# A change to a kernel

A Trainium2 kernel in Tile. Each change is traced through the code before it is run; then its result is given, and at the end why.

## The inputs

From the reference program:

~~~python
D_MODEL = 1024
BATCH = 1
SEQ = 1024
DEPTH = 2
GRID_W = 64
CTX_LEN = 256
N_EVEN = (DEPTH + 1) // 2
N_ODD = DEPTH // 2
EPS = 1e-6
ROPE_HEAD_DIM = 64
ROPE_FREQS = ROPE_HEAD_DIM // 4
ROPE_BASE = 10000.0
SC_WIDTH = D_MODEL // 2
DA_HEADS = 4
DA_HEAD_DIM = ROPE_HEAD_DIM
DA_V_DIM = 2 * DA_HEAD_DIM
DA_QK_WIDTH = DA_HEADS * 2 * DA_HEAD_DIM
DA_WIDTH = DA_HEADS * DA_V_DIM
Q_BLOCK = 128
EVEN_SPLITS = (SC_WIDTH, 2 * SC_WIDTH, 3 * SC_WIDTH, 3 * SC_WIDTH + DA_QK_WIDTH, 3 * SC_WIDTH + 2 * DA_QK_WIDTH)
EVEN_IN = 3 * SC_WIDTH + 2 * DA_QK_WIDTH + DA_WIDTH
EVEN_OUT = SC_WIDTH + DA_WIDTH
POOL_WINDOWS = (2, 4, 8, 16)
POOL_RADII = tuple(w // 2 for w in POOL_WINDOWS)
POOL_GROUPS = 4
POOL_WIDTH = D_MODEL // 2
POOL_GROUP_DIM = POOL_WIDTH // POOL_GROUPS
RET_HEADS = 4
RET_QK_DIM = ROPE_HEAD_DIM
RET_V_DIM = 2 * RET_QK_DIM
RET_QK_WIDTH = RET_HEADS * RET_QK_DIM
RET_WIDTH = RET_HEADS * RET_V_DIM
RET_CHUNK = 128
ODD_OUT = POOL_WIDTH + RET_WIDTH
~~~

The reference program's inputs, by name, type and shape:

~~~text
x: float32 [1, 1024, 1024]
c: float32 [1, 1024]
ctx: float32 [1, 256, 1024]
c_ctx: float32 [1024]
mod_w: float32 [2, 1024, 6144]
mod_b: float32 [2, 6144]
norm1_g: float32 [2, 1024]
norm2_g: float32 [2, 1024]
ev_w_in: float32 [1, 1024, 3072]
ev_w_out: float32 [1, 1024, 1024]
sc_conv_w: float32 [1, 3, 512]
da_q_norm: float32 [1, 64]
da_k_norm: float32 [1, 64]
da_lq1: float32 [1, 64]
da_lk1: float32 [1, 64]
da_lq2: float32 [1, 64]
da_lk2: float32 [1, 64]
da_subln_g: float32 [1, 128]
od_w_in: float32 [1, 1024, 2048]
od_w_out: float32 [1, 1024, 1024]
pool_w: float32 [1, 4, 128, 128]
pool_scale: float32 [1, 512]
ret_decay_f: float32 [1, 4]
ret_decay_b: float32 [1, 4]
ret_gn_g: float32 [1, 128]
ffn_w_up: float32 [2, 1024, 5632]
ffn_conv_w: float32 [2, 3, 2816]
ffn_conv_b: float32 [2, 2816]
ffn_w_down: float32 [2, 2816, 1024]
~~~

## The kernel

This version passes the check below. Parts that the changes do not touch are left out, as marked.

~~~python
from contextlib import ExitStack, nullcontext
from functools import partial
import numpy as np
import concourse.bass as bass
import concourse.tile as tile
from concourse import mybir
F32 = mybir.dt.float32
F32R = mybir.dt.float32r
AF = mybir.ActivationFunctionType
ALU = mybir.AluOpType
AX = mybir.AxisListType
PSUM = bass.MemoryType.PSUM
DRAM = bass.MemoryType.DRAM
P = 128
D = 1024
SEQ = 1024
CTX = 256
TOT = SEQ + CTX
GRID_W = 64
FF = 2816
NF = FF // P
EPS = 1e-6
LAM0 = 0.2
RC = 256
_VECS = [("n1g0", 8), ("n2g0", 8), ("n1g1", 8), ("n2g1", 8), ("modb0", 48), ("modb1", 48), ("scw", 12),
         ("fcw0", 66), ("fcw1", 66), ("fcb0", 22), ("fcb1", 22), ("subg", 1), ("gng", 1), ("psc", 4),
         ("dcol", 4), ("drep", 8)]
VOFF = {}
_o = 0
for _n, _c in _VECS:
    VOFF[_n] = (_o, _c)
    _o += _c
NV = _o
PLAIN = 2
PRE = 3
FEAT = (("g", 0), ("p", 3), ("g", 1), ("p", 2), ("g", 2), ("p", 1), ("p", 0), ("g", 3))
RFILL = [2, 3, 4, 5, 5, 6, 7, 7, 8, 9, 9, 10, 11, 12, 13, 14, 15, 15, 16]
GAHEAD = 3
XLOAD = (1, 2, 3, 4, 6, 8, 10, 12)
NORM0 = (67, 70)
DOWN = ((1, 0, 0), (5, 1, 4), (6, 1, 0), (3, 1, 0), (7, 1, 4), (2, 0, 0), (4, 0, 4))
MODT = 4
MOD0 = "VTVVTVVTVTVVTVVT"
class Pool:
    def __init__(self, pool, tags):
        self.pool, self.tags = pool, tags
    def tile(self, shape, dt, tag=None, name=None, bufs=None):
        tag, bufs = self.tags.get(tag, (tag, bufs))
        return self.pool.tile(shape, dt, tag=tag, name=name, bufs=bufs)
def drain(gen):
    for _ in gen:
        pass
def pace(gen, i, n, total):
    for _ in range((i + 1) * total // n - i * total // n):
        next(gen, None)
def weave(*gens):
    live = [[g, n, 0] for g, n in gens]
    while live:
        e = min(live, key=lambda e: (e[2] + 0.5) / e[1])
        if next(e[0], StopIteration) is StopIteration:
            live.remove(e)
        e[2] += 1
class WStream:
    def __init__(self, nc, pool, units, ahead):
        self.nc, self.pool, self.units, self.ahead = nc, pool, units, ahead
        self.out, self.emitted, self.i = [], 0, 0
    def load(self, u, raw=None):
        if raw is None:
            raw = self.pool.tile([P, 1024], F32, tag="wr", name="wr", bufs=2)
        o = raw if len(u.shape) == 2 else raw.rearrange("p (a b) -> p a b", a=u.shape[1])
        self.last = self.nc.sync.dma_start(o, u)
        return raw
    def split(self, raw, eng):
        n = raw.shape[1]
        hi = self.pool.tile([P, 1024], F32R, tag="wh", name="wh", bufs=5)[:, :n]
        self.nc.scalar.copy(hi, raw)
        lo = self.pool.tile([P, 1024], F32R, tag="wl", name="wl", bufs=5)[:, :n]
        eng.tensor_tensor(lo, raw, hi.bitcast(F32), op=ALU.subtract)
        return hi, lo
    def _emit(self):
        nc, u = self.nc, self.units[self.emitted]
        if callable(u):
            self.out.append(u())
        else:
            self.out.append(self.split(self.load(u), nc.vector))
        self.emitted += 1
    def prefetch(self):
        while self.emitted < min(len(self.units), self.i + 1 + self.ahead):
            self._emit()
    def get(self):
        self.prefetch()
        r = self.out[self.i]
        self.out[self.i] = None
        self.i += 1
        return r
class Net:
    def __init__(self, nc, tc, ctx, I, O):
        self.nc, self.tc, self.ctx, self.I, self.O = nc, tc, ctx, I, O
        self.const = ctx.enter_context(tc.tile_pool(name="const", bufs=1))
        self.ring = ctx.enter_context(tc.tile_pool(name="ring", bufs=2))
        self.tmp = Pool(ctx.enter_context(tc.tile_pool(name="tmp", bufs=1)), {"t2k": ("t2k", 4)})
        self.dram = ctx.enter_context(tc.tile_pool(name="dram", bufs=1, space=DRAM))
        c = self.const
        self.ccol = c.tile([P, 8, 2], F32, name="ccol")
        nc.sync.dma_start(self.ccol, I["ccol"])
        self.vec = c.tile([P, NV], F32, name="vec")
        nc.scalar.dma_start(self.vec, I["vec"])
        self.ident = c.tile([P, P], F32, name="ident")
        nc.scalar.dma_start(self.ident, I["ident"])
        self.ones = c.tile([P, 1], F32, name="ones")
        nc.vector.memset(self.ones, 1.0)
        self.mhalf = c.tile([P, 8], F32, name="mhalf")
        nc.vector.memset(self.mhalf, -0.5)
        dt = lambda n, s: self.dram.tile(s, F32, name=n)
# ... lines 115 to 123 left out
        self.v2D = dt("v2D", [TOT, 512])
        self.sgD = dt("sgD", [512, SEQ])
        self.pvD = dt("pvD", [512, SEQ])
        self.mix2 = dt("mix2", [D, SEQ])
# ... lines 128 to 141 left out
    def ffn_plan(G):
        plan, due = [], None
        for f0 in range(0, NF, G):
            n = min(G, NF - f0)
            for f in range(f0, f0 + n):
                plan.append(("u", f, 1))
                if due is not None:
                    plan.append(due)
                    due = None
            due = ("d", f0, n)
        return plan + [due]
    def _ffn_units(self, units, L, G):
        up, dn = self.I[f"w_up{L}"], self.I[f"w_dn{L}"]
        for kind, f, n in self.ffn_plan(G):
            units.extend([up[f, 0], up[f, 1]] if kind == "u" else [dn[f + j] for j in range(n)])
    def _lat_units(self, units, L):
        up, dn = self.I[f"w_up{L}"], self.I[f"w_dn{L}"]
        units.extend([up[f, i] for f in range(PLAIN) for i in range(2)])
        first = range(PLAIN, PLAIN + PRE)
        units.extend([partial(self.up_unit, up, f, 0) for f in first])
        units.extend([partial(self.up_unit, up, f, i, i == 1) for f in first for i in range(1, 4)])
        units.extend([partial(self.up_unit, up, f, i) for f in range(PLAIN + PRE, NF) for i in range(4)])
        units.extend([partial(self.down_unit, dn, p, f) for p, _, _ in DOWN for f in range(0, NF // 2, 2)])
    def v(self, name, i=0, n=1):
        o = VOFF[name][0] + i
        return self.vec[:, o:o + n]
    def mm3(self, out, L, R, first, last, chained=False):
        mm = partial(self.nc.tensor.matmul, skip_group_check=True) if chained else self.nc.tensor.matmul
        mm(out, L[0], R[0], start=first, stop=False)
        mm(out, L[0], R[1], start=False, stop=False)
        self.last_mm = mm(out, L[1], R[0], start=False, stop=last)
    def gemm(self, out, W, hs, T, rot=0):
        hs = hs[rot:] + hs[:rot]
        wh = W[0].rearrange("p (k m) -> p k m", k=8)
        wl = W[1].rearrange("p (k m) -> p k m", k=8)
        for k in range(8):
            self.mm3(out, (wh[:, k, :], wl[:, k, :]), (hs[k][:, 0, :T], hs[k][:, 1, :T]), k == 0, k == 7)
    def gemm_tok(self, out, W, hs, o):
        for k in range(8):
            wh, wl = (a.rearrange("p (k n) -> p k n", k=2)[:, k % 2, :] for a in W[k // 2])
            self.mm3(out, (hs[k][:, 0, o:o + P], hs[k][:, 1, o:o + P]), (wh, wl), k == 0, k == 7)
    def mod_start(self, hp, psA, first):
        nc, tc, I = self.nc, self.tc, self.I
        c = self.const
        self.silc = c.tile([P, 8, 2], F32, name="silc")
        nc.scalar.activation(self.silc, self.ccol, AF.Silu)
        self.modA = c.tile([P, 16, 2], F32, name="modA")
        self.modB = c.tile([P, 32, 2], F32, name="modB")
        self.modC = c.tile([P, 48, 4], F32, name="modC")
        self.modD = c.tile([P, 16, 4], F32, name="modD")
        gs = c.tile([P, 8, 2], F32, name="gsA")
        self.gs = {(0, 1, v): gs[:, :, v] for v in range(2)}
        self.last_mm = None
        crow = self.crow = self.bgp.tile([P, 2, 1024], F32, name="crow")
        for v in range(2):
            for h in range(2):
                rb = psA.tile([P, 512], F32, tag="tp", name="crb")
# ... lines 199 to 203 left out
        with tc.tile_pool(name="ms", bufs=1) as ms:
            nt = 0
            for i in range(16):
                k, mt = i // 2, i // 2 + i % 2 * 8
                w = hp.tile([P, 1024], F32, tag="h", name="msw")
                e = MOD0[i]
                if e == "T":
                    nc.sync.dma_start(w, I["mod0k"][nt])
                    nt += 1
                    ps = psA.tile([P, 512], F32, tag="tp", name="msps")[:, :2]
# ... lines 214 to 229 left out
    def matvec(self, w, nv, dst, pool):
        for v in range(nv):
            j = pool.tile([P, 1024], F32, tag="mbj", name="mbj", bufs=1)
            self.nc.vector.scalar_tensor_tensor(j, in0=w, scalar=1.0, in1=self.crow[:, v, :], op0=ALU.mult,
                                                op1=ALU.mult, accum_out=dst(v))
    def gscale(self, gname, sc):
        t = self.const.tile([P, 8], F32, name=f"gs{len(self.gs)}")
        self.nc.vector.scalar_tensor_tensor(t, in0=sc, scalar=1.0, in1=self.v(gname, 0, 8), op0=ALU.add, op1=ALU.mult)
        return t
    def mod_rest0(self):
        nc, I, bgp = self.nc, self.I, self.bgw
        for mt in range(32):
            w = bgp.tile([P, 1024], F32, tag="mbw", name="mbw", bufs=2)
            with self.tc.issue_after(self.ws.last.ins):
                nc.sync.dma_start(w, I["mod0T"][16 + mt])
            self.matvec(w, 2, lambda v: self.modB[:, mt, v:v + 1], bgp)
            yield
        mb = self.v("modb0", 16, 32)
        nc.vector.tensor_tensor(self.modB, self.modB, mb.unsqueeze(2).broadcast_to([P, 32, 2]), op=ALU.add)
        for v in range(2):
            self.gs[(0, 2, v)] = self.gscale("n2g0", self.modB[:, 16:24, v])
# ... lines 251 to 280 left out
    def mod_piece(self, w, c, d):
        self.nc.vector.scalar_tensor_tensor(w, in0=w, scalar=1.0, in1=c, op0=ALU.mult, op1=ALU.mult, accum_out=d)
    def rstd(self, st, n, scale, bias, tmp):
        nc = self.nc
        vv = tmp.tile([P, 8], F32, tag="sm", name="vv", bufs=8)[:, :n]
        nc.vector.tensor_scalar(vv, st, scale, bias, op0=ALU.mult, op1=ALU.add)
        r = tmp.tile([P, 8], F32, tag="sm", name="rr", bufs=8)[:, :n]
        self.last_pow = nc.gpsimd.tensor_tensor(r, vv, self.mhalf[:, :n], op=ALU.pow)
        return r
    def in_order(self):
        return self.tc.issue_after(self.last_mm.ins) if self.last_mm else nullcontext()
    def colsum(self, st, sq, n):
        with self.in_order():
            for j in range(n):
                self.nc.tensor.matmul(st[:, j:j + 1], sq[:, j * P:(j + 1) * P], self.ones, start=True, stop=True)
    def bcast(self, rb, r, n):
        with self.in_order():
            for j in range(n):
                self.nc.tensor.transpose(rb[:, j * P:(j + 1) * P], r[:, j:j + 1].broadcast_to([P, P]), self.ident)
    def norm(self, xk, T, gs, sh, alloc, tmp, ps, hs, fast=False, keep=None, late=False, on_pe=False):
# ... lines 301 to 303 left out
        if on_pe:
            st = ps.tile([P, 512], F32, tag="st", name="st", bufs=1)
        for k in range(8):
            s = tmp.tile([P, 512], F32, tag="t2k", name="sq")[:, :T]
            nc.scalar.activation(s, xk(k), AF.Square)
            if on_pe:
                for j in range(n):
                    nc.tensor.matmul(st[:, j:j + 1], s[:, j * P:(j + 1) * P], self.ones, start=k == j == 0, stop=k == 7,
                                     skip_group_check=True)
                continue
# ... lines 314 to 318 left out
        if not on_pe:
# ... lines 320 to 322 left out
            st = ps.tile([P, 512], F32, tag="st", name="st", bufs=1)
            self.colsum(st, acc[0], n)
        r = self.rstd(st[:, :n], n, 1.0 / D, EPS, tmp)
        yield
        gs = gs() if callable(gs) else gs
        rb = ps.tile([P, 512], F32, tag="tp", name="rb")
        self.bcast(rb, r, n)
        for k in range(8):
            t = keep(k) if keep else tmp.tile([P, 512], F32, tag="t2k", name="nt")[:, :T]
# ... lines 332 to 343 left out
    def rope(self, src, A, B, tmp):
        nc = self.nc
        m1 = tmp.tile([P, 512], F32, tag="qr", name="m1")
# ... lines 347 to 349 left out
        m2 = tmp.tile([P, 512], F32, tag="t2k", name="m2")
# ... lines 351 to 356 left out
    def rope_tabs(self, qp):
        nc, I = self.nc, self.I
        cosF = qp.tile([P, 8, 64], F32, name="cosF")
        sinS = qp.tile([P, 8, 64], F32, name="sinS")
        nc.scalar.dma_start(cosF, I["cosF"])
        nc.scalar.dma_start(sinS, I["sinS"])
        return cosF, sinS
    def ev_in(self):
        nc, tc, I = self.nc, self.tc, self.I
        with ExitStack() as s0:
            hp = s0.enter_context(tc.tile_pool(name="hp", bufs=16, reuse_waits="tile"))
            self.bgp = s0.enter_context(tc.tile_pool(name="bgp", bufs=1, reuse_waits="tile"))
            ps = s0.enter_context(tc.tile_pool(name="psA", bufs=2, space=PSUM, reuse_waits="tile"))
            alloc = lambda: hp.tile([P, 2, 512], F32R, tag="h", name="h")
            allocc = lambda: hp.tile([P, 2, CTX], F32R, tag="hc", name="hc", bufs=8)
            hs = {c: [] for c in range(3)}
            chunks = ((2, 256, 1), (0, 512, 0), (1, 512, 0))
            with tc.tile_pool(name="xp", bufs=4, reuse_waits="tile") as xp:
                tl, nm = {}, {}
                def load(c, T):
                    src = I["ctxT"] if c == 2 else I["xT"][c]
                    tl[c] = []
                    for q in range(4):
                        t = xp.tile([P, 2, 512], F32, tag="xr", name="xr", bufs=8)
                        nc.sync.dma_start(t[:, :, :T], src[:, q * 2:(q + 1) * 2, :])
                        tl[c].append(t)
# ... lines 383 to 399 left out
            self.bgw = s0.enter_context(tc.tile_pool(name="bgw", bufs=1, reuse_waits="tile"))
            with tc.tile_pool(name="qkp", bufs=1, reuse_waits="tile") as qp:
                self.ev_qkv(qp, ps, hs)
            with tc.tile_pool(name="gp", bufs=1, reuse_waits="tile") as gp:
                weave((self.ev_gates(gp, ps, hs), 36), (self.mod_rest0(), 32), (self.att_ctx(gp, ps), 30))
    def ev_qkv(self, qp, ps, hs):
        nc, I = self.nc, self.I
        cosF, sinS = self.rope_tabs(qp)
        qkg = qp.tile([P, 4, 64], F32, name="qkg")
# ... lines 409 to 411 left out
        for n, i in (("q", 0), ("k", 2)):
            A = qp.tile([P, 8, 64], F32, name=f"A{n}")
            B = qp.tile([P, 8, 64], F32, name=f"B{n}")
# ... lines 415 to 419 left out
        for proj in ("v", "k", "q"):
            W = [self.ws.get() for _ in range(4)]
            for tt in (8, 9, 0, 1, 2, 3, 4, 5, 6, 7):
                c, o = (2, (tt - 8) * P) if tt >= 8 else (tt // 4, (tt % 4) * P)
                pt = ps.tile([P, 512], F32, tag="mm", name="pt", bufs=5)
                self.gemm_tok(pt, W, hs[c], o)
                if len(late) > 1 or (late and proj == "v"):
                    late.pop(0)()
                if proj == "v":
                    vt = tmp.tile([P, 512], F32, tag="t2k", name="vt")
# ... lines 430 to 437 left out
    def qk_post(self, pt, AB, gain, tt, tmp):
        nc = self.nc
        g3 = lambda a: a.rearrange("p (g d) -> p g d", g=8)
        sq = tmp.tile([P, 512], F32, tag="t2k", name="qsq")
        nc.scalar.activation(sq, pt, AF.Square)
        ss = tmp.tile([P, 8], F32, tag="sm", name="ss", bufs=8)
        nc.vector.tensor_reduce(ss, g3(sq), axis=AX.X, op=ALU.add)
        r = self.rstd(ss, 8, 1.0 / 64, EPS, tmp)
        qn = tmp.tile([P, 512], F32, tag="t2k", name="qn")
        nc.vector.tensor_tensor(g3(qn), g3(pt), r.unsqueeze(2).broadcast_to([P, 8, 64]), op=ALU.mult)
        if tt < 8:
            return self.rope(qn, AB[0][:, tt, :], AB[1][:, tt, :], tmp)
        qr = tmp.tile([P, 512], F32, tag="qr", name="qr")
        nc.vector.tensor_tensor(g3(qr), g3(qn), gain.unsqueeze(1).broadcast_to([P, 8, 64]), op=ALU.mult)
        return qr
    def to_rows(self, qr, dst, tt, tmp, ps, scale=None):
        nc = self.nc
        tp = ps.tile([P, 512], F32, tag="tp", name="tpq")
        for j in range(4):
            nc.tensor.transpose(tp[:, j * P:(j + 1) * P], qr[:, j * P:(j + 1) * P], self.ident)
        to = tmp.tile([P, 512], F32, tag="t2k", name="to")
        if scale is None:
            nc.scalar.copy(to, tp)
        else:
            nc.scalar.mul(to, tp, scale)
        nc.sync.dma_start(dst[:, :, tt * P:(tt + 1) * P], to.rearrange("p (h t) -> p h t", h=4))
    CH = ((2, 256, SEQ), (0, 512, 0), (1, 512, 512))
    def ev_gates(self, gp, ps, hs):
        nc = self.nc
        for i in range(4):
            cs = gp.tile([P, TOT], F32, tag="cs", name="cs", bufs=1)
            W = self.ws.get()
            for c, T, o in self.CH:
                pt = ps.tile([P, 512], F32, tag="mm", name="pc", bufs=5)
# ... lines 472 to 474 left out
            u = gp.tile([P, TOT + 4], F32, tag="u", name="u", bufs=1)
            for z in (0, SEQ + 1, SEQ + 2, TOT + 3):
                nc.gpsimd.memset(u[:, z:z + 1], 0.0)
            W = self.ws.get()
            for c, T, o in self.CH:
                pt = ps.tile([P, 512], F32, tag="mm", name="px", bufs=5)
# ... lines 481 to 484 left out
            cv = gp.tile([P, TOT], F32, tag="cv", name="cv", bufs=1)
# ... lines 486 to 491 left out
            W = self.ws.get()
            for c, T, o in self.CH:
                pt = ps.tile([P, 512], F32, tag="mm", name="pb", bufs=5)
# ... lines 495 to 500 left out
    def att_ctx(self, gp, ps):
        self.att_small(gp)
        yield
        pp = Pool(ps, {"S": ("st", 1), "w": ("tp", 2)})
        ap = Pool(gp, {t: (t, 1) for t in ("kraw", "k0", "k1", "vh", "vl", "qraw", "qa0", "qa1", "qb0", "qb1", "s1", "osq",
                                          "osb", "p0", "p1", "pth", "ptl", "e1", "r1")})
# ... lines 507 to 519 left out
    def att_small(self, pool):
        nc, c = self.nc, self.const
        lq = pool.tile([P, 4, 64], F32, name="lq", tag="lq", bufs=1)
        nc.scalar.dma_start(lq, self.I["lqk"])
        le = c.tile([P, 2], F32, name="le")
# ... lines 525 to 528 left out
        self.nlam = c.tile([P, 1], F32, name="nlam")
        nc.vector.tensor_tensor(self.nlam, le[:, 1:2], le[:, 0:1], op=ALU.subtract)
        nc.vector.tensor_scalar(self.nlam, self.nlam, LAM0, None, op0=ALU.subtract)
        self.subg = c.tile([P, 1], F32, name="subg8")
# ... lines 533 to 562 left out
    def att_head(self, ap, h, t0, N):
        nc = self.nc
        K = []
        n = N // P
        for m in range(2):
            raw = ap.tile([P, N], F32, tag="kraw", name="kraw")
            for d in range(2):
                nc.sync.dma_start(raw[d * 64:(d + 1) * 64, :], self.kT[m * 64:(m + 1) * 64, h, t0:t0 + N])
            kt = ap.tile([P, N], F32R, tag=f"k{m}", name=f"k{m}")
# ... lines 572 to 574 left out
        raw = ap.tile([P, N], F32, tag="kraw", name="vraw")
        nc.sync.dma_start(raw.rearrange("p (t v) -> p t v", t=n),
                          self.vD[t0:t0 + N, h * P:(h + 1) * P].rearrange("(t p) v -> p t v", p=P))
        vh = ap.tile([P, N], F32R, tag="vh", name="vh")
        nc.scalar.copy(vh, raw)
        vl = ap.tile([P, N], F32R, tag="vl", name="vl")
        nc.vector.tensor_tensor(vl, raw, vh.bitcast(F32), op=ALU.subtract)
        return K, vh, vl
    def out_proj(self, xk, T, o, v, src, alloc, tmp, ps, gate):
        nc = self.nc
        tiles = []
        for k in range(8):
            raw = tmp.tile([P, 512], F32, tag="t2k", name="mraw")[:, :T]
# ... lines 588 to 593 left out
        for m in range(8):
            W = self.ws.get()
            pt = ps.tile([P, 512], F32, tag="mm", name="po")
# ... lines 597 to 599 left out
    def conv_silu(self, L, f, a, t, N, silu=True):
        nc = self.nc
        w = [self.v(f"fcw{L}", i * NF + f) for i in range(3)]
        nc.scalar.activation(t, a[:, 1:N + 1], AF.Identity, bias=self.v(f"fcb{L}", f), scale=w[1])
        nc.vector.scalar_tensor_tensor(t, in0=a[:, 0:N], scalar=w[0], in1=t, op0=ALU.mult, op1=ALU.add)
        nc.vector.scalar_tensor_tensor(t, in0=a[:, 2:N + 2], scalar=w[2], in1=t, op0=ALU.mult, op1=ALU.add)
        if silu:
            nc.scalar.activation(t, t, AF.Silu)
    def ffn(self, L, xk, N, hs, G, alloc, big, ps, gate):
        nc = self.nc
        g = {}
        def up(f):
            W = self.ws.get()
            a = big.tile([P, N + 2], F32, tag="a", name="a")
            nc.gpsimd.memset(a[:, 0:1], 0.0)
            nc.gpsimd.memset(a[:, N + 1:N + 2], 0.0)
            pt = ps.tile([P, 512], F32, tag="mm", name="pab")
            self.gemm(pt[:, :N], W, hs, N, 4)
            W = self.ws.get()
            self.gemm(pt[:, N:2 * N], W, hs, N)
            nc.scalar.copy(a[:, 1:N + 1], pt[:, :N])
            b = big.tile([P, N], F32, tag="b", name="b")
            nc.scalar.mul(b, pt[:, N:2 * N], 0.5)
            t = big.tile([P, N], F32, tag="cv", name="fcv")
            self.conv_silu(L, f, a, t, N, False)
            e = big.tile([P, N], F32, tag="e", name="e")
# ... lines 626 to 631 left out
        def down(f0, n):
            W = [self.ws.get() for _ in range(n)]
            for m0 in range(0, 8, 2):
                pt = ps.tile([P, 512], F32, tag="mm", name="pd")
# ... lines 636 to 651 left out
    def up_unit(self, up, f, i, again=False):
# ... lines 653 to 658 left out
        if i == 1:
            r1 = self.r1 = self.rw.tile([P, 2048], F32, tag="r1", name="r1")
# ... lines 661 to 664 left out
        if i == 2:
            s34 = self.rw.tile([P, 1024], F32, tag="s34", name="s34")
# ... lines 667 to 669 left out
    def prod(self, out, W, half, B, new=True):
        for k in range(4):
            ks = slice((half * 4 + k) * P, (half * 4 + k + 1) * P)
            self.mm3(out, (W[0][:, ks], W[1][:, ks]), (B[k][:, 0, :], B[k][:, 1, :]), new and k == 0, k == 3, True)
    def up_plain(self, L, hs, nm, big, ps):
        nc = self.nc
        W, pt, a = {}, {}, {}
        for n, (f, c, i) in enumerate((f, c, i) for c in range(2) for f in range(2) for i in range(2)):
            if c == 0:
                W[f, i] = self.ws.get()
            pt[f, c, i] = ps.tile([P, 512], F32, tag="mm", name="pu")
            self.gemm(pt[f, c, i], W[f, i], hs[c], 512, 4 - 4 * i)
            if n == 0:
                drain(nm)
            if i and (c or f == 0):
                if f not in a:
                    a[f] = self.a_tile(big)
# ... lines 687 to 689 left out
            if i and c:
                t = big.tile([P, SEQ], F32, tag="cv", name="fcv", bufs=2)
# ... lines 692 to 696 left out
    def a_tile(self, big):
        a = big.tile([P, SEQ + 2], F32, tag="a", name="a", bufs=1)
        self.nc.gpsimd.memset(a[:, 0:1], 0.0)
        self.nc.gpsimd.memset(a[:, SEQ + 1:SEQ + 2], 0.0)
        return a
    def up_sums(self, hs, alloc):
        nc = self.nc
        T = {i: [None] * 4 for i in (1, 2, 3, 4)}
        def split(i, k, w):
            t = T[i][k] = alloc[i]()
            nc.scalar.copy(t[:, 0, :], w)
            V.tensor_tensor(t[:, 1, :], w, t.bitcast(F32)[:, 0, :], op=ALU.subtract)
        V = nc.vector
        w12, w22 = [hs[2](k) for k in range(4)], [hs[2](k + 4) for k in range(4)]
        b11, b21 = ([t.bitcast(F32) for t in hs[0][i:i + 4]] for i in (0, 4))
        for k in range(4):
            w3 = self.tmp.tile([P, 512], F32, tag="t2k", name="w3")
# ... lines 714 to 720 left out
        for k in range(4):
            w4 = self.tmp.tile([P, 512], F32, tag="t2k", name="w4")
# ... lines 723 to 726 left out
    def up_pre(self, hs, ps):
        W = self.ws.get()
        pt = []
        for half, B in ((0, hs[0][:4]), (1, hs[0][4:])):
            pt.append(ps.tile([P, 512], F32, tag="mm", name="P0"))
            self.prod(pt[-1], W, half, B)
        return pt
    def up_pair(self, L, f, hs, T, big, ps, pre=None):
        nc = self.nc
        B11, B21, B22 = hs[0][:4], hs[0][4:], hs[1][4:]
        t2k = lambda n: self.tmp.tile([P, 512], F32, tag="t2k", name=n)
        u = lambda n: big.tile([P, 512], F32, tag="u", name=n, bufs=3)
        a = self.a_tile(big)
        t = big.tile([P, SEQ], F32, tag="cv", name="fcv", bufs=2)
        p1, u2, p5 = t2k("p1"), t2k("u2"), u("p5")
        V = nc.vector.tensor_tensor
        if pre:
            A, C = pre
            nc.scalar.copy(p1, A)
            yield
        else:
            W0 = self.ws.get()
            A, C = (ps.tile([P, 512], F32, tag="mm", name=n) for n in ("PA", "PC"))
# ... lines 750 to 759 left out
        B = ps.tile([P, 512], F32, tag="mm", name="PB")
# ... lines 761 to 778 left out
    def down_unit(self, dn, p, f):
        nc, ws = self.nc, self.ws
        H = NF // 2
        n = min(2, H - f)
        src = lambda i, j: dn[j * H + f:j * H + f + n, :, i * 512:(i + 1) * 512].rearrange("f p m -> p f m")
        V = nc.vector.tensor_tensor
        new = lambda: self.ring.tile([P, 1024], F32, tag="wr", name="wr", bufs=2)[:, :n * 512]
# ... lines 786 to 788 left out
        if p == 5:
            S = self.dS[f] = self.dalloc()[:, :n * 512]
# ... lines 791 to 793 left out
        S = self.dS[f]
# ... lines 795 to 799 left out
    def down(self, xk, galloc, ps, gate, done):
        nc = self.nc
        H = NF // 2
        steps = [(p, f) for p, _, _ in DOWN for f in range(H)]
        T, gs = {}, {}
        def load(p, f):
            raw = self.tmp.tile([P, 512], F32, tag="t2k", name="gr")
# ... lines 807 to 830 left out
        for p, c, m0 in DOWN:
            chain = {1: "A", 6: "A", 7: "A", 4: "A", 5: "B", 3: "B", 2: "C"}[p]
            new = chain not in pt
            if new:
                pt[chain] = [ps.tile([P, 512], F32, tag="mm", name="pd") for _ in range(4)]
            for f in range(H):
                while loads and len(steps) - len(loads) <= i + GAHEAD:
                    load(*loads.pop(0))
                if f % 2 == 0:
                    W = self.ws.get()
# ... lines 841 to 852 left out
    def ret_small(self):
        nc, c = self.nc, self.const
        lgc = c.tile([P, 4], F32, name="lgc")
        nc.scalar.activation(lgc, self.v("dcol", 0, 4), AF.Exp)
        nc.vector.tensor_scalar(lgc, lgc, -1.0, None, op0=ALU.mult)
        lgr = c.tile([P, 4, 2], F32, name="lgr")
        nc.scalar.activation(lgr, self.v("drep", 0, 8).rearrange("p (h f) -> p h f", h=4), AF.Exp)
        nc.vector.tensor_scalar(lgr, lgr, -1.0, None, op0=ALU.mult)
        cdec = c.tile([P, 4], F32, name="cdec")
        nc.scalar.activation(cdec, lgc, AF.Exp, scale=float(RC))
        kpos = c.tile([P, 2, 2], F32, name="kpos")
        nc.scalar.dma_start(kpos, self.I["kpos"])
        kdc = c.tile([P, 2, 4, 2], F32, name="kdc")
# ... lines 866 to 868 left out
        self.qsc = c.tile([P, 1], F32, name="qsc")
# ... lines 870 to 872 left out
    def od_tok(self, qp, ps, hs):
# ... lines 874 to 876 left out
        def kdecay(kv, tt):
            kd = tmp.tile([P, 512], F32, tag="t2k", name="kd").rearrange("p (h f d) -> p h f d", h=4, f=2)
            c = self.kdc[:, tt % 2]
            nc.vector.tensor_tensor(kd, kv.unsqueeze(2).broadcast_to([P, 4, 2, 64]),
                                    c.unsqueeze(3).broadcast_to([P, 4, 2, 64]), op=ALU.mult)
            nc.sync.dma_start(self.kdD[tt * P:(tt + 1) * P], kd.rearrange("p h f d -> p h (f d)"))
        late = []
        for proj in ("qk", "v"):
            W = [self.ws.get() for _ in range(4)]
            for tt in (4, 5, 6, 7, 0, 1, 2, 3, 8, 9):
                c, o = (2, (tt - 8) * P) if tt >= 8 else (tt // 4, (tt % 4) * P)
                pt = ps.tile([P, 512], F32, tag="mm", name="pt")
                self.gemm_tok(pt, W, hs[c], o)
                if len(late) > 1 or (late and proj == "v"):
                    late.pop(0)()
                if proj == "v":
                    vt = tmp.tile([P, 512], F32, tag="t2k", name="vt")
# ... lines 894 to 902 left out
    def od_feat(self, fp, ps, hs):
        nc = self.nc
        for kind, b in FEAT:
            W = self.ws.get()
            for c in range(2):
                pt = ps.tile([P, 512], F32, tag="mm", name="pf")
                self.gemm(pt, W, hs[c], 512)
                t = self.tmp.tile([P, 512], F32, tag="t2k", name="ft")
                nc.scalar.activation(t, pt, AF.Copy if kind == "p" else AF.Silu)
                dst = self.pvD if kind == "p" else self.sgD
                nc.sync.dma_start(dst[b * P:(b + 1) * P, c * 512:(c + 1) * 512], t)
                yield
    def pool_group(self, g, rp, ps, pw, ecnt):
        nc = self.nc
        R = (1, 2, 4, 8)[g]
        N = SEQ
        L = N + 2 * R
        a = rp.tile([P, SEQ + 16], F32, tag="pa", name="pa", bufs=1)
# ... lines 921 to 924 left out
        while w < 2 * R:
            n = L - 2 * w + 1
            nx = rp.tile([P, SEQ + 16], F32, tag="pt", name="ptree", bufs=2)
            nc.vector.tensor_tensor(nx[:, :n], cur[:, 0:n], cur[:, w:w + n], op=ALU.add)
            cur, w = nx, 2 * w
        sm = rp.tile([P, SEQ + 16], F32, tag="pt", name="psum", bufs=2)
# ... lines 931 to 937 left out
        for c in range(2):
            pt = ps.tile([P, 512], F32, tag="rst", name="pp")
            nc.tensor.matmul(pt, pw[:, g, :], y[:, c * 512:(c + 1) * 512], start=True, stop=True)
            o = rp.tile([P, 512], F32, tag="ry", name="po")
# ... lines 942 to 944 left out
    def ret_tabs(self, rp):
        nc, I = self.nc, self.I
        t = {}
        for n, s in (("absd", [P, 2, RC]), ("msk", [P, 2, 2, RC]), ("qpos", [P, RC]), ("pool_w", [P, 4, P]),
                     ("ecnt", [P, 4, 2, 8])):
            t[n] = rp.tile(s, F32, name=n, tag=n, bufs=1)
            nc.scalar.dma_start(t[n], I[n])
        return t
    def ret_states(self, h, rp, ps, t, out):
        nc = self.nc
        M = rp.tile([P, 2, RC], F32, tag="M", name="M")
        M2 = rp.tile([P, 2, RC], F32, tag="am", name="M2")
# ... lines 957 to 960 left out
        QD = rp.tile([P, RC], F32, tag="QD", name="QD")
        nc.scalar.activation(QD, t["qpos"], AF.Exp, scale=self.lgc[:, h:h + 1])
        V = rp.tile([P, 10, P], F32, tag="V", name="V")
        nc.sync.dma_start(V, self.v2D[:, h * P:(h + 1) * P].rearrange("(t p) v -> p t v", p=P))
        kd = rp.tile([P, 10, P], F32, tag="kd", name="kdt")
        nc.sync.dma_start(kd, self.kdD[:, h, :].rearrange("(t p) v -> p t v", p=P))
        q = rp.tile([P, SEQ], F32, tag="q", name="q")
        for d in range(2):
            nc.sync.dma_start(q[d * 64:(d + 1) * 64, :], self.qkT[0:64, h, :])
        kT = rp.tile([64, SEQ], F32, tag="kT", name="kTt")
        nc.sync.dma_start(kT, self.qkT[64:128, h, :])
        yield
        St = rp.tile([P, 4, P], F32, tag="St", name="St")
        kvs = {}
        for c in (4, 0, 1, 2, 3):
            if c in (4, 2):
                kp = ps.tile([P, 4, P], F32, tag="at", name="kv")
# ... lines 978 to 982 left out
        F, B = slice(0, 64), slice(64, 128)
# ... lines 984 to 993 left out
    def ret_scores(self, c, rp, ps, e):
        nc, q, kT = self.nc, e["q"], e["kT"]
        cs = slice(c * RC, (c + 1) * RC)
        at = ps.tile([P, 2, RC], F32, tag="at", name="at")
        for t in range(2):
            j0 = c * RC + t * P
            nc.tensor.matmul(at[:, t, :], kT[:, j0:j0 + P], q[0:64, cs], start=True, stop=True)
        am = rp.tile([P, 2, RC], F32, tag="am", name="am")
        nc.vector.tensor_tensor(am, at, e["M"], op=ALU.mult)
        qd = rp.tile([P, RC], F32, tag="qd", name="qd")
        nc.vector.tensor_tensor(qd, q[:, cs], e["QD"], op=ALU.mult)
        e["am"], e["qd"] = am, qd
    def ret_out(self, c, rp, ps, e, am, qd):
        nc, V = self.nc, e["V"]
        if c % 2 == 0:
            e["o"] = ps.tile([P, 512], F32, tag="o", name="o")
        o = e["o"]
        oc = o[:, (c % 2) * RC:(c % 2 + 1) * RC]
        for t in range(2):
            nc.tensor.matmul(oc, V[:, c * 2 + t, :], am[:, t, :], start=t == 0, stop=False)
        nc.tensor.matmul(oc, e["St"][:, c, :], qd, start=False, stop=True)
        if c % 2 == 1:
            sq = e["sq"] = self.tmp.tile([P, 512], F32, tag="t2k", name="rsq")
            nc.scalar.activation(sq, o, AF.Square)
            y = e["y"] = rp.tile([P, 512], F32, tag="ry", name="ry")
            nc.scalar.mul(y, o, self.v("gng"))
    def ret_stats(self, h, c0, rp, ps, sq, y):
        nc = self.nc
        st = ps.tile([P, 512], F32, tag="rst", name="rst")
        self.colsum(st, sq, 4)
        r = self.rstd(st[:, :4], 4, 1.0 / P, EPS, rp)
        sg = rp.tile([P, 512], F32, tag="sg", name="sg")
        nc.sync.dma_start(sg, self.sgD[h * P:(h + 1) * P, c0:c0 + 512])
        return r, sg
    def ret_norm(self, h, c0, rp, ps, r, sg, y):
        nc = self.nc
        nc.vector.tensor_tensor(y, y, sg, op=ALU.mult)
        rb = ps.tile([P, 512], F32, tag="rst", name="rrb")
        self.bcast(rb, r, 4)
        nc.vector.tensor_tensor(y, y, rb, op=ALU.mult)
        nc.sync.dma_start(self.mix2[512 + h * P:512 + (h + 1) * P, c0:c0 + 512], y)
    def retention(self, rp, ps, feat, t):
        done = [0]
        e = [{} for _ in range(4)]
        late = []
        pools = []
        def fill(n):
            while done[0] < n:
                next(feat, None)
                done[0] += 1
                kind, b = FEAT[(done[0] - 1) // 2]
                if kind == "p" and done[0] % 2 == 0:
                    pools.append(self.pool_group(b, rp, ps, t["pool_w"], t["ecnt"]))
                    next(pools[-1])
                    late.append((item + 3, lambda: next(pools.pop(0))))
        def at(n, f, *a):
            late.append((n, lambda: f(*a)))
        item = 0
        gen = self.ret_states(0, rp, ps, t, e[0])
        for n in RFILL[:2]:
            next(gen)
            fill(n)
        prev = None
        for item in range(17):
            h, c = item // 4, item % 4
            if h < 4:
                self.ret_scores(c, rp, ps, e[h])
                if c in (0, 2) and h < 3:
                    if c == 0:
                        gen = self.ret_states(h + 1, rp, ps, t, e[h + 1])
                    next(gen)
            for w in [w for w in late if w[0] <= item]:
                late.remove(w)
                w[1]()
            if prev:
                h1, c1, am, qd = prev
                self.ret_out(c1, rp, ps, e[h1], am, qd)
                if c1 % 2:
                    a = (h1, (c1 - 1) * RC, rp, ps)
                    def stats(a=a, sq=e[h1]["sq"], y=e[h1]["y"], item=item):
                        r = self.ret_stats(*a, sq, y)
                        at(item + 2, lambda: self.ret_norm(*a, *r, y))
                    at(item + 1, stats)
            prev = h < 4 and (h, c, e[h]["am"], e[h]["qd"])
            fill(RFILL[2 + item])
        for _ in range(3):
            item += 1
            for w in [w for w in late if w[0] <= item]:
                late.remove(w)
                w[1]()
    def attention(self):
        nc, tc, I = self.nc, self.tc, self.I
        B = self.modB
        with ExitStack() as s:
            cp = s.enter_context(tc.tile_pool(name="cp", bufs=1, reuse_waits="tile"))
            ap = s.enter_context(tc.tile_pool(name="ap", bufs=1, reuse_waits="tile"))
            pp = s.enter_context(tc.tile_pool(name="psS", bufs=1, space=PSUM, reuse_waits="tile"))
            xc = cp.tile([P, 8, CTX], F32, name="xc")
            xk = lambda k: xc[:, k, :]
            s4c = lambda: cp.tile([P, 2, CTX], F32R, tag="s4c", name="s4c", bufs=14)
            tmp = self.tmp
            ps = Pool(pp, {"mm": ("mm", 3), "tp": ("mm", 3), "st": ("mm", 3)})
            def chain():
                op = self.out_proj(xk, CTX, SEQ, 1, self.mix, s4c, tmp, ps, lambda m, v: B[:, m, v:v + 1])
                next(op)
                nc.sync.dma_start(xc, I["ctxT"])
                yield
                yield from op
                hs = []
                yield from self.norm(xk, CTX, self.gs[(0, 2, 1)], lambda k: B[:, 8 + k, 1:2], s4c, tmp, ps, hs, True)
                big = Pool(cp, {"a": ("a", 2), "b": ("b", 1), "cv": ("cv", 2), "e": ("e", 1)})
                yield from self.ffn(0, xk, CTX, hs, 4, s4c, big, ps, lambda m: B[:, 24 + m, 1:2])
                nc.sync.dma_start(self.xcD, xc)
            at = Pool(ap, {t: (t, 2) for t in ("k0", "k1", "vh", "vl", "qa0", "qa1", "qb0", "qb1", "s1", "p0", "p1",
                                               "e1", "r1")})
            pw = Pool(pp, {"w": ("w", 2), "S": ("S", 1)})
            ch = chain()
            for _ in range(11):
                next(ch)
            weave((ch, 9 + 2 + 22 + 6 * 4 - 11), (self.att_lat(at, pw), 68))
    def rest(self, stop=99):
        nc, tc, I, O = self.nc, self.tc, self.I, self.O
# ... lines 1116 to 1118 left out
        p4 = p4s.enter_context(tc.tile_pool(name="s4", bufs=16, reuse_waits="tile"))
        s4 = lambda: p4.tile([P, 2, 512], F32R, tag="s4", name="s4")
        def x_tiles(c):
            es = ExitStack()
            xp = es.enter_context(tc.tile_pool(name=f"x{c}", bufs=1, side="right", reuse_waits="tile"))
            x = xp.tile([P, 8, 512], F32, name=f"x{c}")
            def load(src):
                for m in range(0, 8, 2):
                    nc.sync.dma_start(x[:, m:m + 2, :], src[c, :, m:m + 2, :])
                    yield
            return es, (lambda k: x[:, k, :]), load
        def tail(L, xin, xmid, src, gate1, gs, sh, gate2, done, step=lambda phase, i, alloc: None):
            with ExitStack() as s:
                p2 = s.enter_context(tc.tile_pool(name="s5", bufs=1, reuse_waits="tile"))
                s5 = lambda: p2.tile([P, 2, 512], F32R, tag="s5", name="s5", bufs=8)
                s6 = lambda: p2.tile([P, 2, 512], F32R, tag="s6", name="s6", bufs=4)
                pF = s.enter_context(tc.tile_pool(name="psF", bufs=1, space=PSUM, reuse_waits="tile"))
                ps = Pool(pF, {t: ("mm", 8) for t in ("mm", "tp", "st")})
                hs = [[], []]
                e1, x1, load1 = x_tiles(1)
# ... lines 1139 to 1146 left out
                def spill(c, x):
                    for m in range(0, 8, 2):
                        o = xmid[c, :, m:m + 2, :]
                        nc.sync.dma_start(o, x(slice(m, m + 2)))
# ... lines 1151 to 1155 left out
                with tc.tile_pool(name="fl", bufs=1, reuse_waits="tile") as fl:
# ... lines 1157 to 1162 left out
                    T = self.up_sums(hs + [x1], {1: s4, 2: s5, 3: s5, 4: s6})
                    e1.close()
                    with tc.tile_pool(name="rw", bufs=1, reuse_waits="tile") as rw:
# ... lines 1166 to 1168 left out
                        alloc = (lambda: rw.tile([P, 512], F32, tag="cr1", name="cr1"),
                                 lambda: rw.tile([P, 256], F32, tag="mw1", name="mw1", bufs=3))
# ... lines 1171 to 1176 left out
                self.dalloc = lambda: p4.tile([P, 1024], F32, tag="s4", name="s4f")
                self.dS = {}
                turn = [0]
                def galloc():
                    turn[0] += 1
                    return s6() if turn[0] % 3 == 0 else s5()
# ... lines 1183 to 1189 left out
        def done0(c, m, xk, ps):
            nc.sync.dma_start(self.xD[1][c, :, m, :], xk[c](m))
            if m == 7:
                pn.pool, pn.tags = ps.pool, ps.tags
                nm.append(self.norm(xk[c], 512, lambda: self.gs[(1, 1, 0)], lambda k: C[:, k, 0:1], s4, tmp, pn, hs[c], True,
                                    late=True))
                next(nm[-1])
        mods = []
        def step0(phase, i, alloc):
            if phase == 0:
                if i == 0:
                    mods.append(self.mod_layer1(*alloc, True))
                pace(mods[0], i, 7 * (NF - PLAIN), 129)
            if phase == 1 and i in NORM0:
                next(nm[0])
# ... lines 1205 to 1208 left out
        with ExitStack() as s:
            pG = s.enter_context(tc.tile_pool(name="psG", bufs=1, space=PSUM, reuse_waits="tile"))
            ps = Pool(pG, {"mm": ("mm", 2), "at": ("at", 2), "o": ("o", 2), "rst": ("rst", 2), "tp": ("rst", 2), "st": ("rst", 2)})
            with ExitStack() as s2:
                qp = s2.enter_context(tc.tile_pool(name="qk1", bufs=1, reuse_waits="tile"))
                s4c = lambda: qp.tile([P, 2, CTX], F32R, tag="s4c", name="s4c", bufs=8)
                xc = qp.tile([P, 8, CTX], F32, name="xc1")
# ... lines 1216 to 1228 left out
                mp = s.enter_context(tc.tile_pool(name="mp", bufs=1, side="right", reuse_waits="tile"))
                md = s2.enter_context(tc.tile_pool(name="md", bufs=1, side="right", reuse_waits="tile"))
                mods.append(self.mod_layer1(lambda: md.tile([P, 512], F32, tag="cr2", name="cr2"),
                                            lambda: md.tile([P, 512], F32, tag="mw2", name="mw2", bufs=4), False))
# ... lines 1233 to 1239 left out
            with ExitStack() as s2:
                rp = s2.enter_context(tc.tile_pool(name="rp", bufs=1, reuse_waits="tile"))
                rr = Pool(rp, {t: (t, 2) for t in ("am", "qd", "ry", "rsq", "sg", "M", "QD", "V", "q", "St", "kT")} | {"kd": ("kd", 1)})
                self.retention(rr, ps, self.od_feat(rp, ps, hs), tabs)
        if stop < 3:
# ... lines 1245 to 1251 left out
class AttBlock:
    def __init__(self, net, ap, pp, h, q0, Q, head, k0, nk):
# ... lines 1254 to 1258 left out
        for m in range(2):
            raw = ap.tile([P, Q], F32, tag="qraw", name="qraw")
            for d in range(2):
                nc.sync.dma_start(raw[d * 64:(d + 1) * 64, :], net.qT[m * 64:(m + 1) * 64, h, q0:q0 + Q])
            a = ap.tile([P, Q], F32R, tag=f"qa{m}", name=f"qa{m}")
            nc.scalar.copy(a, raw)
            b = ap.tile([P, Q], F32R, tag=f"qb{m}", name=f"qb{m}")
            nc.vector.tensor_tensor(b, raw, a.bitcast(F32), op=ALU.subtract)
            self.q.append((a, b))
        self.s1 = ap.tile([P, 4], F32, tag="s1", name="s1")
        self.sq = net.tmp.tile([P, 512], F32, tag="t2k", name="osq")[:, :Q]
        self.o = net.tmp.tile([P, 512], F32, tag="t2k", name="osb")[:, :Q]
        self.st = {}
    def scores(self, qt):
        nc, ap, nk = self.nc, self.ap, self.nk
        qs = slice(qt * P, (qt + 1) * P)
        s2 = ap.tile([P, 4], F32, tag="s2", name="s2", bufs=4)
        p = []
        for m in range(2):
            sv = self.pp.tile([P, nk], F32, tag="S", name="S")
# ... lines 1279 to 1283 left out
            e = ap.tile([P, nk], F32, tag=f"p{m}", name=f"p{m}")
            nc.scalar.activation(e, sv, AF.Exp, bias=s2[:, m:m + 1],
                                 accum_out=self.s1[:, qt:qt + 1] if m == 0 else s2[:, 2:3])
            p.append(e)
        self.st[qt] = (p, s2)
    def combine(self, qt):
        nc = self.nc
        p, s2 = self.st[qt]
        nc.vector.reciprocal(s2[:, 3:4], s2[:, 2:3])
        nc.vector.scalar_tensor_tensor(s2[:, 3:4], in0=s2[:, 3:4], scalar=self.net.nlam, in1=self.s1[:, qt:qt + 1],
                                       op0=ALU.mult, op1=ALU.mult)
        if COMB[qt] == 0:
            nc.vector.scalar_tensor_tensor(p[0], in0=p[1], scalar=s2[:, 3:4], in1=p[0], op0=ALU.mult, op1=ALU.add)
        else:
            nc.scalar.mul(p[1], p[1], s2[:, 3:4])
            nc.gpsimd.tensor_tensor(p[0], p[0], p[1], op=ALU.add)
    def product(self, qt):
        nc, ap, net = self.nc, self.ap, self.net
        nkt = self.nk // P
        p = self.st.pop(qt)[0][0]
        if qt % 2 == 0:
            self.pt = [ap.tile([P, nkt, 256], F32R, tag=t, name=t) for t in ("pth", "ptl")]
        pth, ptl = self.pt
        cs = slice((qt % 2) * P, (qt % 2 + 1) * P)
        for k0 in range(0, nkt, 4):
            n = min(4, nkt - k0)
            tp = self.pp.tile([P, 4, P], F32, tag="w", name="tpp")
# ... lines 1311 to 1315 left out
        if qt % 2 == 1:
            pv = self.pp.tile([P, 512], F32, tag="w", name="pv")[:, :256]
# ... lines 1318 to 1323 left out
    def stats(self):
        nc, ap, net, s1 = self.nc, self.ap, self.net, self.s1
        n = self.Q // P
        st = self.pp.tile([P, 512], F32, tag="w", name="ost")
        net.colsum(st, self.sq, n)
        e = ap.tile([P, 4], F32, tag="e1", name="e1")
        nc.vector.scalar_tensor_tensor(e[:, :n], in0=s1[:, :n], scalar=EPS, in1=s1[:, :n], op0=ALU.mult, op1=ALU.mult)
        nc.vector.scalar_tensor_tensor(e[:, :n], in0=st[:, :n], scalar=1.0 / P, in1=e[:, :n], op0=ALU.mult, op1=ALU.add)
        self.r = ap.tile([P, 4], F32, tag="r1", name="r1")
        nc.gpsimd.tensor_tensor(self.r[:, :n], e[:, :n], net.mhalf[:, :n], op=ALU.pow)
    def out(self):
        nc, net, o = self.nc, self.net, self.o
        rb = self.pp.tile([P, 512], F32, tag="w", name="orb")
        net.bcast(rb, self.r, self.Q // P)
        nc.vector.tensor_tensor(o, o, rb[:, :self.Q], op=ALU.mult)
        nc.sync.dma_start(net.mix[512 + self.h * P:512 + (self.h + 1) * P, self.q0:self.q0 + self.Q], o)
COMB = (0, 0, 0, 0)
def build(nc, tc, I, O, stop=99):
    with ExitStack() as ctx:
        n = Net(nc, tc, ctx, I, O)
        n.ev_in()
        n.attention()
        if stop >= 1:
            n.rest(stop)
        return n
def _cols(a):
    a = np.asarray(a).reshape(-1)
    return a.reshape(-1, P).T
def _units(w):
    M = w.shape[1]
    return w.reshape(8, P, M // P, P).transpose(2, 1, 0, 3).reshape(M // P, P, 1024)
def _tok(w):
    return w.reshape(4, 2, P, 512).transpose(0, 2, 1, 3).reshape(4, P, 1024)
def layout(**inp):
    a = {k: np.asarray(v) for k, v in inp.items()}
    f = np.float32
    A = {}
# ... lines 1361 to 1420 left out
def declare(nc, arrays):
    I = {k[3:]: nc.dram_tensor(k, list(v.shape), F32, kind="ExternalInput").ap() for k, v in arrays.items()}
    O = {"out": nc.dram_tensor("out", [2, P, 8, 512], F32, kind="ExternalOutput").ap()}
    return I, O
def kernel(**inputs):
    import concourse.bacc as bacc
    from concourse.bass_utils import run_bass_kernel_spmd
    arrays = layout(**inputs)
    nc = bacc.Bacc("TRN2", target_bir_lowering=False, num_devices=1)
    I, O = declare(nc, arrays)
    with tile.TileContext(nc) as tc:
        build(nc, tc, I, O)
    r = run_bass_kernel_spmd(nc, [arrays], core_ids=[0])
    o = np.asarray(r.results[0]["out"])
    return o.transpose(0, 3, 2, 1).reshape(1, SEQ, D)
~~~

## The check

Each version is built for the chip and then run in the instruction-level simulator with its race detector on. The run must end, and the outputs must be finite and agree with the reference within bounds. A version can fail by a data race, a semaphore race, a deadlock, NaN or inf, wrong values, a read of memory that it has not written, or a refusal by the build. The simulator fills memory that was never written with NaN and refuses most reads of bytes that still belong to an earlier tile. Tile gives a tile its slot at its first write; tiles of one tag take their slots in the order in which the code first writes them, while other ready work may be reordered; a deadlock over slots is found when the kernel is built.

## Change 1, to the kernel above

~~~diff
--- before.py
+++ after.py
@@ -34,7 +34,7 @@
 PLAIN = 2
 PRE = 3
 FEAT = (("g", 0), ("p", 3), ("g", 1), ("p", 2), ("g", 2), ("p", 1), ("p", 0), ("g", 3))
-RFILL = [2, 3, 4, 5, 5, 6, 7, 7, 8, 9, 9, 10, 11, 12, 13, 14, 15, 15, 16]
+RFILL = [2, 3, 4, 5, 5, 6, 7, 7, 8, 9, 9, 10, 11, 12, 13, 14, 15, 15, 15]
 GAHEAD = 3
 XLOAD = (1, 2, 3, 4, 6, 8, 10, 12)
 NORM0 = (67, 70)
@@ -1021,10 +1021,11 @@
         nc = self.nc
         st = ps.tile([P, 512], F32, tag="rst", name="rst")
         self.colsum(st, sq, 4)
-        r = self.rstd(st[:, :4], 4, 1.0 / P, EPS, rp)
+        return self.rstd(st[:, :4], 4, 1.0 / P, EPS, rp)
+    def ret_gate(self, h, c0, rp):
         sg = rp.tile([P, 512], F32, tag="sg", name="sg")
-        nc.sync.dma_start(sg, self.sgD[h * P:(h + 1) * P, c0:c0 + 512])
-        return r, sg
+        self.nc.sync.dma_start(sg, self.sgD[h * P:(h + 1) * P, c0:c0 + 512])
+        return sg
     def ret_norm(self, h, c0, rp, ps, r, sg, y):
         nc = self.nc
         nc.vector.tensor_tensor(y, y, sg, op=ALU.mult)
@@ -1072,7 +1073,8 @@
                     a = (h1, (c1 - 1) * RC, rp, ps)
                     def stats(a=a, sq=e[h1]["sq"], y=e[h1]["y"], item=item):
                         r = self.ret_stats(*a, sq, y)
-                        at(item + 2, lambda: self.ret_norm(*a, *r, y))
+                        sg = self.ret_gate(*a[:3]) if item < 16 else None
+                        at(item + 2, lambda: self.ret_norm(*a, r, sg or self.ret_gate(*a[:3]), y))
                     at(item + 1, stats)
             prev = h < 4 and (h, c, e[h]["am"], e[h]["qd"])
             fill(RFILL[2 + item])
@@ -1081,6 +1083,7 @@
             for w in [w for w in late if w[0] <= item]:
                 late.remove(w)
                 w[1]()
+            fill(16)
     def attention(self):
         nc, tc, I = self.nc, self.tc, self.I
         B = self.modB
~~~

### Trace

1. Hunks in order.
 - `RFILL`: the last entry drops from 16 to 15, so `fill` at item 16 stops at 15.
 - `ret_stats` now returns only `r`. The new `ret_gate(h, c0, rp)` makes the tile `sg` (tag "sg", [P, 512] F32) and loads it from `sgD`.
 - `stats` in `retention`: the gate load stays there if `item < 16`. Otherwise it moves into the item+2 lambda through `sg or self.ret_gate(*a[:3])`.
 - Trailing loop: `fill(16)` is added at the end of each of three passes.
 Touched: PSUM tags "mm" and "rst", SBUF tags "sg" and "t2k", DRAM `sgD`, the PE order edges through `last_mm`, and the queue `nc.sync`.

2. Does `od_feat` still run to its end? `FEAT` has 8 entries with two yields each, so 16 steps. `RFILL[2 + item]` gives item 0: 4, item 1: 5, item 2: 5, item 13: 14, item 14: 15, item 15: 15, item 16: 15. After the loop `done[0]` is 15. The first trailing pass has item 17 and runs `fill(16)`, one `next`, which is block ("g", 3) with c = 1. Passes 18 and 19 find `done[0] < 16` false. All 16 steps are issued, and the 16th still runs only to its `yield`, after its `dma_start`.

3. Which `sgD` bytes does each gate load need, and when are they written? A pair (h, c) with c odd has item 4h+c, `ret_out` one item later, `stats` at the item after that, and `ret_norm` one more later.
 - First: h=0, c=1: `ret_out` at item 2 (captured `item` = 2), `stats` at 3, `ret_norm` at 4. It reads rows 0:128, columns 0:512, from step 1. `RFILL[0]` = 2 covers steps 1 and 2 before item 0.
 - Middle: h=1, c=3: item 7, captured 8, load at 9. Rows 128:256, columns 512:1024 come from ("g", 1) c=1, which is step 6. `RFILL[5]` = 6 is item 3, long before.
 - h=2, c=1 and c=3: steps 9 and 10, that is `RFILL[9]` = 9 at item 7 and `RFILL[11]` = 10 at item 9. The loads are at items 11 and 13.
 - h=3, c=1: item 13, captured 14, load at 15. It needs step 15, issued by `fill(15)` at the end of item 14. In time by one item.
 - h=3, c=3: item 15, captured 16, so `sg` is None. `stats` runs at 17, the lambda at 18. Step 16 is issued at the end of pass 17.
 So every load follows its write in program order, and the write is a tracked access to the DRAM tile `sgD`.

4. Is that enough for the DMA pair at the end? The Trainium skill's DMA page states that two DMAs through one queue are not ordered and that the second needs the first's completion semaphore. Here `sgD` is a pool tile, and Tile derives the read-after-write wait from its access history because the write is traced first. The load at pass 18 therefore waits for the store of step 16. Placed at pass 17, inside `stats`, it would have preceded the store; `item < 16` is exactly what excludes that, since the only captured value of 16 or more is 16.

5. Python bindings. `a` is `(h1, (c1 - 1) * RC, rp, ps)`, so `a[:3]` matches `(h, c0, rp)`. `ret_norm(*a, r, sg, y)` matches `h, c0, rp, ps, r, sg, y`. `a`, `sq`, `y` and `item` are default arguments of `stats`; `r` and `sg` are its locals, so no late rebinding occurs. `stats` uses its own `item` in `at(item + 2, ...)`, hence 18 and not a later value. Arguments are evaluated before the call, so `ret_gate` issues its DMA before the multiply reads `sg`.

6. `sg or ...` tests the truth of a tile. An ordinary object is true, and one with a length gives 128 or a similar count. A truth method that raises cannot be excluded from the printed lines, but nothing there suggests one. Were it false, a second load into "sg" would be issued from the same bytes, with the same value: no wrong number results.

7. Slots of "sg": `rr` gives two. Loads at 15 and 18; the tile of item 15 is last read by `ret_norm` at item 16. Never more than one is live, so no cycle can come from this tag.

8. "t2k" holds 4 slots. In the passing order at item 16: `rsq` of (3, 3) in `ret_out`, then `ft` of step 16, then `colsum` at 17. Now: `rsq`, `colsum`, then `ft`. The order of first writes in the tag is the same. `rsq` is freed by `colsum`, which precedes `ft` and does not depend on it.

9. PSUM. "mm" has 2 slots: step 16's `pf` takes the slot of step 14's, evacuated by `nc.scalar.activation(t, pt, ...)`. "rst" has 2: `st` at 17 and `rrb` at 18; `st` is read by `rstd`. The pool group appended at step 14 (item 13) runs at item 16, before either. Tags "mm" and "rst" are different tiles and thus banks, so the new neighbours on PE share none.

10. Could `issue_after` close a ring? `colsum` at 17 sits behind `last_mm`, which is now step 15's last matmul instead of step 16's. `bcast` at 18 sits behind step 16's last matmul. Step 16's gemm needs `W` (fetched in step 15 by `ws.get`), `hs`, and a "mm" slot; none waits on `bcast`, `ret_norm` or the gate. The edges point only backward in program order.

11. Is accumulation disturbed by the move? Step 16's gemm starts with `start=True` at k=0 on its own "mm" tile. The Trainium skill's PSUM page says such a start clears bits over one bank and the quadrants written; that bank belongs to `pf` alone. The "rst" columns are single matmuls with start and stop, so nothing is left open between them.

12. Lifetimes at exit. `retention` still issues step 16 and the last `ret_norm` before `rp` closes. Pass 18 runs the lambda and pass 19 has nothing due. The store to `mix2` rows 896:1024, columns 512:1024 is still issued. The weight stream sees the same number of `get` calls in the same order. Lines of `rest` and `tail` are partly left out; none of the printed ones reads `sgD`.

13. Weighing. No fault follows from the steps. The riskiest new access is the gate load for h=3, columns 512:1024, at pass 18; it is closed by `fill(16)` at the end of pass 17, which traces the `sgD` store first. The forecast is that the version will pass, with a small remainder for the truth test of step 6 and unseen lines.

Verdict before the run: it passes the check (chance of passing: 92 in 100).

### Result

The version passed the check.

## Why change 1 passed

A near version produced NaN or inf:

~~~text
NonfiniteError: sgD_88 has 65536 nan elements, 100%
~~~

From that version to this one:

~~~diff
--- before.py
+++ after.py
@@ -1022,8 +1022,9 @@
         st = ps.tile([P, 512], F32, tag="rst", name="rst")
         self.colsum(st, sq, 4)
-        r = self.rstd(st[:, :4], 4, 1.0 / P, EPS, rp)
+        return self.rstd(st[:, :4], 4, 1.0 / P, EPS, rp)
+    def ret_gate(self, h, c0, rp):
         sg = rp.tile([P, 512], F32, tag="sg", name="sg")
-        nc.sync.dma_start(sg, self.sgD[h * P:(h + 1) * P, c0:c0 + 512])
-        return r, sg
+        self.nc.sync.dma_start(sg, self.sgD[h * P:(h + 1) * P, c0:c0 + 512])
+        return sg
     def ret_norm(self, h, c0, rp, ps, r, sg, y):
         nc = self.nc
@@ -1073,5 +1074,6 @@
                     def stats(a=a, sq=e[h1]["sq"], y=e[h1]["y"], item=item):
                         r = self.ret_stats(*a, sq, y)
-                        at(item + 2, lambda: self.ret_norm(*a, *r, y))
+                        sg = self.ret_gate(*a[:3]) if item < 16 else None
+                        at(item + 2, lambda: self.ret_norm(*a, r, sg or self.ret_gate(*a[:3]), y))
                     at(item + 1, stats)
             prev = h < 4 and (h, c, e[h]["am"], e[h]["qd"])
~~~

The fragile access is the last gate load, head 3, columns 512:1024. `RFILL` now ends at 15, so the sixteenth `od_feat` step, ("g", 3) with c = 1, is traced only by the new `fill(16)`. In the trailing loop that call stands after the due `late` entries. `stats` for this pair was captured with `item` = 16 and runs at 17, before `fill(16)` of that pass; `ret_norm` is due at 18, after it.

The line that keeps it right is `sg = self.ret_gate(*a[:3]) if item < 16 else None`. It skips the load at 17 and lets `sg or self.ret_gate(*a[:3])` trace it at 18, after the store to `sgD`. Tile then has a traced write for the load to wait on.

The near version differs only here: its `ret_stats` loaded `sg` at 17, before the store existed in the trace. Its message, `sgD_88 has 65536 nan elements, 100%`, fits: the slice [128, 512] has 65536 elements, all unwritten. The message names the tensor, not the instruction; this last load is the one that program order places before its store.

The rule comes from the code's trace order, with the simulator's NaN fill showing it. Every earlier gate load comes after its store; the closest, at item 15, follows `fill(15)` of item 14. Nothing was run on a chip.

The trace in hindsight. The forecast was right. Step 4 decided it: it saw that a load at pass 17 would precede the store and that `item < 16` excludes exactly that case, which is what the near run shows. Step 3's schedule supports it; the recounted items and `RFILL` entries agree, as do the "sg" loads of step 7. The pass settles step 6's doubt so far that the truth test did not break this run; whether it yielded true or caused a repeated load is not shown. Step 12 noted that `rest` and `tail` are partly left out; the verdict did not hang on them.

To carry over. When a producer step in a hand-scheduled loop is moved later, recount the item at which each consumer load is traced and check that it comes after the producing store in program order, the last pair above all.
